# A change to a kernel

A Trainium2 kernel in Tile for eight cores. Each change is traced through the code before it is run; then its result is given, and at the end why.

## The inputs

From the reference program:

~~~python
D_MODEL = 1024
BATCH = 1
SEQ = 128
DEPTH = 1
DEC_BATCH = 1
DEC_SEQ = 1024
PAST_LEN = 128
GRID_W = 64
N_HEADS = 16
HEAD_DIM = 64
D_RWKV = N_HEADS * HEAD_DIM
D_CONV = D_MODEL
CONV_W = 3
D_DECAY_LORA = 64
D_AAA_LORA = 64
D_GATE_LORA = 128
D_FF = 4 * D_MODEL
N_BRANCH = 2
D_IN_PROJ = 3 * D_RWKV + 2 * D_DECAY_LORA + 2 * D_AAA_LORA + D_GATE_LORA + 3 * D_CONV + N_BRANCH * D_MODEL
EPS = 1e-6
LNX_EPS = 64e-5
kernel_name = 'bidir_rwkv7_shortconv_flow_step'
_drawn_inputs = setup_float32
def setup_float32(seed: int = 0) -> dict:
    key = jax.random.key(0)
    ks = jax.random.split(key, 32)
    def nrm(i, shape, scale):
        return scale * jax.random.normal(ks[i], shape, dtype=jnp.float32)
    st_shape = (DEC_BATCH, DEPTH, N_HEADS, HEAD_DIM, HEAD_DIM)
    return {
        'x_prompt': nrm(0, (BATCH, SEQ, D_MODEL), 1.0),
        'x_sample': nrm(1, (DEC_BATCH, DEC_SEQ, D_MODEL), 1.0),
        'state_rwkv_fwd': nrm(2, st_shape, 0.5),
        'state_rwkv_bwd': nrm(3, st_shape, 0.5),
        'c': nrm(4, (DEC_BATCH, D_MODEL), 1.0),
        'c_ctx': nrm(5, (D_MODEL,), 1.0),
        'norm1_g': 1.0 + nrm(6, (DEPTH, D_MODEL), 0.05),
        'norm2_g': 1.0 + nrm(7, (DEPTH, D_MODEL), 0.05),
        'w_ada': nrm(8, (DEPTH, D_MODEL, 6 * D_MODEL), 0.5 * D_MODEL ** -0.5),
        'b_ada': nrm(9, (DEPTH, 6 * D_MODEL), 0.02),
        'w_in': nrm(10, (DEPTH, D_MODEL, D_IN_PROJ), D_MODEL ** -0.5),
        'w0': -1.0 + nrm(11, (DEPTH, 2, D_RWKV), 0.3),
        'w2': nrm(12, (DEPTH, 2, D_DECAY_LORA, D_RWKV), 0.1),
        'a0': nrm(13, (DEPTH, 2, D_RWKV), 0.1),
        'a2': nrm(14, (DEPTH, 2, D_AAA_LORA, D_RWKV), 0.5 * D_AAA_LORA ** -0.5),
        'g2': nrm(15, (DEPTH, D_GATE_LORA, D_RWKV), D_GATE_LORA ** -0.5),
        'k_k': 0.85 + nrm(16, (DEPTH, D_RWKV), 0.05),
        'k_a': 1.0 + nrm(17, (DEPTH, D_RWKV), 0.05),
        'r_k': nrm(18, (DEPTH, N_HEADS, HEAD_DIM), 0.1),
        'lnx_w': 1.0 + nrm(19, (DEPTH, D_RWKV), 0.05),
        'lnx_b': nrm(20, (DEPTH, D_RWKV), 0.02),
        'conv_w': nrm(21, (DEPTH, CONV_W, D_CONV), CONV_W ** -0.5),
        'w_pa': nrm(22, (DEPTH, D_RWKV, D_MODEL), D_RWKV ** -0.5),
        'w_pb': nrm(23, (DEPTH, D_CONV, D_MODEL), D_CONV ** -0.5),
        'w_o': nrm(24, (DEPTH, D_MODEL, D_MODEL), D_MODEL ** -0.5),
        'w_ff1': nrm(25, (DEPTH, D_MODEL, D_FF), D_MODEL ** -0.5),
        'w_ff2': nrm(26, (DEPTH, D_FF, D_MODEL), D_FF ** -0.5),
        'final_norm_g': 1.0 + nrm(27, (D_MODEL,), 0.05),
    }
def setup_float32(seed=0):
    import zlib
    import numpy as np
    out = dict(_drawn_inputs(seed))
    spreads = {}
    factors = {'state_rwkv_fwd': 8.0,
     'state_rwkv_bwd': 8.0,
     'k_k': 22.925,
     'lnx_w': 8.0,
     'lnx_b': 42.744,
     'norm2_g': 3.048}
    for name, (base, spread) in spreads.items():
        noise = np.random.default_rng([zlib.crc32(name.encode()), seed]).standard_normal(out[name].shape)
        drawn = base * np.exp(spread * noise) if base else spread * noise
        out[name] = __import__('jax').numpy.asarray(drawn.astype(out[name].dtype))
    for name, factor in factors.items():
        out[name] = (out[name] * factor).astype(out[name].dtype)
    return out
def setup_inputs():
    return {k: jnp.asarray(v).astype(jnp.bfloat16) for k, v in setup_float32(0).items()}
~~~

## The kernel

This version passes the check below. Parts that the changes do not touch are left out, as marked.

~~~python
import math
from contextlib import ExitStack
import ml_dtypes
import numpy as np
from concourse import bass, mybir
from concourse.kernels.custom_comms.mesh import (
    tile_mesh_allgather_device,
    tile_mesh_alltoall_device,
)
BF = mybir.dt.bfloat16
F32 = mybir.dt.float32
AF = mybir.ActivationFunctionType
ALU = mybir.AluOpType
GROUPS = [list(range(8))]
AXES = ("core_a", "core_b", "hbm")
C0 = 0.5 * math.exp(-0.5)
# ... lines 17 to 24 stand in the diff
        "b_ada": (None, AXES),
        "w0": (None, None, AXES),
        "w2": (None, None, None, AXES),
        "a0": (None, None, AXES),
        "a2": (None, None, None, AXES),
        "g2": (None, None, AXES),
        "k_k": (None, AXES),
        "k_a": (None, AXES),
        "r_k": (None, AXES, None),
        "lnx_w": (None, AXES),
        "lnx_b": (None, AXES),
        "conv_w": (None, None, AXES),
    }
def _constants():
    i = np.arange(64)
    row, col = np.meshgrid(i, i, indexing="ij")
    parts, where, at = [], {}, 0
# ... lines 42 to 48 left out
    put("ident", np.eye(128))
# ... lines 50 to 65 left out
def kernel(tc, ins, outs):
# ... lines 67 to 69 left out
    with es:
        main = es.enter_context(tc.sbuf_pool(name="main", bufs=1))
        class Region:
            def __init__(self, lo, hi):
                self.at, self.hi = lo, hi
            def tile(self, shape, dt, name):
                n = int(np.prod(shape[1:])) * (4 if dt == F32 else 2)
                n = (n + 31) // 32 * 32
                t = main.tile(shape, dt, name=name, tag=name, offset=self.at)
                self.at += n
                assert self.at <= self.hi, (name, self.at, self.hi)
                return t
        A0, B0, C0_, P0, END = 0, 65536, 65536 + 49152, 65536 + 49152 + 65536, 212800
        sb = Region(P0, END)
        se = Region(A0, B0)
        sx = Region(B0, C0_)
        pz = es.enter_context(tc.psum_pool(name="pz", bufs=2))
# ... lines 87 to 90 left out
        def wps(shape, dt=F32):
            return pw.tile(shape, dt, tag="w", name="wps")
        def cps(shape, dt=F32):
            return pc.tile(shape, dt, tag="c", name="cps")
        pid = sync.partition_id()
        cnp, cw = _constants()
        cdram = nc.inline_tensor(cnp, name="consts")
        cst = sb.tile([128, cnp.shape[1]], BF, name="cst")
        def K(name):
# ... lines 100 to 106 stand in the diff
        epsl = sb.tile([128, 1], F32, name="epsl")
# ... lines 108 to 117 stand in the diff
        start = ExitStack()
        start.enter_context(tc.manual_schedule(engines={ET_.SP, ET_.PE, ET_.DVE, ET_.Activation}))
        zero = se.tile([128, 512], BF, name="zero")
        dve.memset(zero[:], 0.0)
        for _ in range(10):
            pwarm = zps([128, 512])
            pe.matmul(pwarm[:], lhsT=zero[:, 0:128], rhs=zero[:], start=True, stop=True)
        dve.memset(eps6[:], 1e-6)
# ... lines 126 to 134 stand in the diff
        def vload(eng, half, name, ap, n):
            eng.dma_start(out=vrow[half][at[half] : at[half] + n, :], in_=ap)
            rows[name] = 32 * half + at[half]
            at[half] += n
        def by128(ap):
            return ap.rearrange("(a b) -> a b", b=128)
        w2s = sb.tile([128, 128], BF, name="w2s")
        a2s = sb.tile([128, 128], BF, name="a2s")
        g2s = sb.tile([128, 128], BF, name="g2s")
        stl = sb.tile([128, 2, 64], BF, name="stl")
# ... lines 145 to 196 stand in the diff
            pe.transpose(pv[:, 0:n], vrow[half][:, :], ident[0:n, 0:n])
            dve.tensor_copy(vec[:, 32 * half : 32 * half + n], pv[:, 0:n])
# ... lines 199 to 205 stand in the diff
        dve.tensor_tensor(
            out=sc[:].rearrange("p k c -> p c k"),
            in0=cth[:].rearrange("p (c k) -> p c k", c=2),
            in1=vec[:, 0:16].rearrange("p (c k) -> p c k", c=2),
            op=ALU.mult,
        )
        pm = zps([128, 6, 2])
        for t in range(6):
            for kt in range(8):
# ... lines 215 to 240 stand in the diff
        sh1, sc1, gt1, sh2, sc2, gt2 = [modall[:, 8 * j : 8 * j + 8, :] for j in range(6)]
        m1 = sb.tile([128, 8, 2], F32, name="m1")
        m2 = sb.tile([128, 8, 2], F32, name="m2")
        g1h = sb.tile([128, 8, 2], F32, name="g1h")
        dve.scalar_tensor_tensor(out=m1[:], in0=sc1, scalar=1.0, in1=V("g1", 0, 8).unsqueeze(2).to_broadcast([128, 8, 2]), op0=ALU.add, op1=ALU.mult)
        tok = [slice(0, 128), slice(128, 144)]
        def modulate(eng, out, in_, kt, s):
            if eng is act:
# ... lines 249 to 267 stand in the diff
        lo_at = sb.at
        loall = sb.tile([128, 8, 3, 144], BF, name="loall")
        def low_rank():
            pl = wps([128, 3, 144])
            for j in range(3):
# ... lines 273 to 280 stand in the diff
                loall[:].rearrange("p r j t -> p r (j t)"),
                lo[:].rearrange("p j t -> p (j t)"),
                "R p f -> S p R f",
                replica_groups=GROUPS,
            )
            dve.tensor_copy(wz[3][:, 0, 0:1], lo[:, 2, 0:1])
# ... lines 287 to 301 stand in the diff
        kT = r_base.tile([128, 1152], BF, name="kT")
        kkn = r_base.tile([128, 1152], BF, name="kkn")
        vT = r_base.tile([128, 1152], BF, name="vT")
        upad = r_conv.tile([128, 16, 66], BF, name="upad")
        ppad = r_conv.tile([128, 130], BF, name="ppad")
        cvo = r_conv.tile([128, 1152], BF, name="cvo")
        kk0 = r_kk.tile([128, 1152], BF, name="kk0")
        kks = r_kk.tile([128, 1152], BF, name="kks")
# ... lines 310 to 322 stand in the diff
        cgs = r_hi.tile([128, 8, 3, 144], BF, name="cgs")
        kds_at = r_hi.at
        kds = r_hi.tile([128, 1152], BF, name="kds")
        gout = r_hi.tile([128, 1152], BF, name="gout")
        ccz = sb.tile([128, 1152], BF, name="ccz")
        cgr_at = sb.at
        cgr = sb.tile([128, 8, 3, 144], BF, name="cgr")
        xa_at = sb.at
        xa = sb.tile([128, 8, 144], BF, name="xa")
        xar = sb.tile([128, 8, 144], BF, name="xar")
        Pm = Region(B0 + 18432, B0 + 18432 + 6144).tile([128, 36, 64], BF, name="Pm")
# ... lines 334 to 350 left out
        def zpieces(g, evac):
            def piece(r0, n):
                ps = zps([128, 2, 144])
                for kt in range(8):
                    pe.matmul(ps[:], lhsT=wz[g][:, kt, :], rhs=xall[:, r0 : r0 + n, kt, :], start=kt == 0, stop=kt == 7)
                evac(r0, n, ps)
            return [lambda r0=r0: piece(r0, 2) for r0 in (0, 2, 4, 6)]
        def sview(t, r0, n):
            a = r0 * 128 + (128 if r0 >= 4 else 0)
            return t[:, a : a + n * 128].rearrange("p (r t) -> p r t", r=n)
        def pview(t, r0, n):
            return t[:, 512 + r0 * 16 : 512 + (r0 + n) * 16].rearrange("p (r t) -> p r t", r=n)
        def ev_copy(dst):
            def ev(r0, n, ps):
                act.activation(sview(dst, r0, n), ps[:, 0:n, 0:128], AF.Copy)
                act.activation(pview(dst, r0, n), ps[:, 0:n, 128:144], AF.Copy)
            return ev
        tanhs = []
        def ev_copy_dve(dst):
            def ev(r0, n, ps):
                dve.tensor_copy(sview(dst, r0, n), ps[:, 0:n, 0:128])
                dve.tensor_copy(pview(dst, r0, n), ps[:, 0:n, 128:144])
            return ev
        def ev_gate(j):
            def ev(r0, n, ps):
                tanhs.append(act.activation(cgs[:, r0 : r0 + n, j, :], ps[:, 0:n, :], AF.Tanh, scale=0.5))
            return ev
        def ev_u(r0, n, ps):
            dve.tensor_tensor(out=sview(ccz, r0, n), in0=ps[:, 0:n, 0:128], in1=sview(ccz, r0, n), op=ALU.mult)
            dve.tensor_tensor(out=pview(ccz, r0, n), in0=ps[:, 0:n, 128:144], in1=pview(ccz, r0, n), op=ALU.mult)
        def ev_cb(r0, n, ps):
            dve.tensor_tensor(out=cgs[:, r0 : r0 + n, 0, 0:128], in0=ps[:, 0:n, 0:128], in1=sview(cvo, r0, n), op=ALU.mult)
            dve.tensor_tensor(out=cgs[:, r0 : r0 + n, 0, 128:144], in0=ps[:, 0:n, 128:144], in1=pview(cvo, r0, n), op=ALU.mult)
# ... lines 384 to 390 left out
        def conv_tap(j):
# ... lines 392 to 397 left out
            dve.tensor_tensor(out=cvo[:], in0=cvo[:], in1=kds[:], op=ALU.add)
        def w3(name):
            return ins[name][0].rearrange("(a p) m -> p a m", p=128)
        wpb = Region(C0_ - 16384, C0_).tile([128, 8, 1024], BF, name="wpb")
        wpa = Region(B0, B0 + 16384).tile([128, 8, 1024], BF, name="wpa")
        wo = Region(B0 + 16384, B0 + 32768).tile([128, 8, 1024], BF, name="wo")
        wf1 = [Region(A0 + 8192 * kt, B0).tile([128, 4096], BF, name=f"wf1_{kt}") for kt in range(8)]
        wf2 = [Region(C0_ + 8192 * i, P0).tile([128, 4, 1024], BF, name=f"wf2_{i}") for i in range(8)]
        def mm1152(lhsT, rhs_sample, rhs_prompt):
            for i in range(2):
                a = wps([128, 512])
                pe.matmul(a[:], lhsT=lhsT, rhs=rhs_sample(i), start=True, stop=True)
                yield a, slice(640 * i, 640 * i + 512)
            b = wps([128, 128])
# ... lines 412 to 420 left out
                loall[rows_, :, j, 128:144],
            )
        hw0 = sb.tile([128, 4], F32, name="hw0")
        dve.tensor_scalar(out=hw0[:, 0:2], in0=V("w0", 0, 2), scalar1=0.5, scalar2=None, op0=ALU.mult)
        dve.tensor_scalar(out=hw0[:, 2:4], in0=V("a0", 0, 2), scalar1=0.5, scalar2=None, op0=ALU.mult)
        kah = sb.tile([128, 2], F32, name="kah")
        dve.tensor_scalar(out=kah[:, 0:1], in0=V("k_a"), scalar1=0.5, scalar2=None, op0=ALU.mult)
        dve.tensor_scalar(out=kah[:, 1:2], in0=V("k_a"), scalar1=-0.5, scalar2=1.0, op0=ALU.mult, op1=ALU.add)
# ... lines 429 to 454 stand in the diff
            dve.tensor_tensor(out=AR[d][:, :, 0, :], in0=ch(kkn), in1=ET[:, :, o : o + 64], op=ALU.mult)
            dve.tensor_tensor(out=Bc[d][:], in0=ch(bch), in1=EN[:], op=ALU.mult)
            dve.tensor_tensor(out=AR[d][:, :, 1, :], in0=ch(rT), in1=ET[:, :, 1:65], op=ALU.mult)
            dve.tensor_tensor(out=Kc[d][:], in0=ch(kd[d]), in1=EN[:], op=ALU.mult)
        halfspan = [[(0, 10, 0), (20, 28, 10)], [(10, 20, 8), (28, 36, 0)]]
        unit = [None] * 36
        uof = {}
# ... lines 462 to 476 left out
        def st_AM(u, n, part):
            d, c0 = unit[u]
            src = (Bc, Kc)[part][d]
            p = wps([128, 4, 2, 64])
# ... lines 481 to 486 left out
            else:
                act.activation(out, p[:, 0:n, :, :], AF.Copy)
# ... lines 489 to 491 left out
        def st_T(u0, u1):
            n = u1 - u0
            d, s0 = unit[u0]
            p = wps([128, 2, 5, 64], BF)
            for i in range(n):
                for j, src in ((0, Bc[d]), (1, Kc[d])):
                    for h in range(2):
                        q = quad(h)
                        pe.transpose(p[q, j, i, :], src[q, s0 + i, :], ident[q, q])
            dve.tensor_copy(BK[:, :, u0:u1, :], p[:, :, 0:n, :])
            p2 = wps([128, 5, 64], BF)
            for i in range(n):
                for h in range(2):
                    q = quad(h)
                    pe.transpose(p2[q, i, :], AR[d][q, s0 + i, 0, :], ident[q, q])
            act.activation(At[:, u0:u1, :], p2[:, 0:n, :], AF.Copy)
        def st_Z0(a, b):
# ... lines 509 to 511 left out
            dve.tensor_tensor(out=Zm[:, a:b, :], in0=Zm[:, a:b, :], in1=K("eye2").unsqueeze(1).to_broadcast([128, n, 64]), op=ALU.add)
        def st_X0(u0, u1):
            n = u1 - u0
            p = wps([128, 5, 64], BF)
            for i in range(n):
                for h in range(2):
                    q = quad(h)
                    pe.transpose(p[q, i, :], Zm[q, u0 + i, :], ident[q, q])
            act.activation(Xm[:, u0:u1, :], p[:, 0:n, :], AF.Copy)
# ... lines 521 to 526 left out
        def st_P(u0, u1, m):
            d = unit[u0][0]
            n = u1 - u0
            p = wps([128, 5, 32])
# ... lines 531 to 541 left out
        def st_XZ(u0, u1, m):
            d = unit[u0][0]
            n = u1 - u0
            last = m == LEVELS[-1]
            pz_ = wps([128, 5, 32])
# ... lines 547 to 549 left out
            if not last:
                px = wps([128, 5, 32])
                pairmm(lambda q: px[q, 0:n, :], lambda q: ident[q, q], lambda q: half(Xm[q, u0:u1, :], m, d), True, False)
# ... lines 553 to 555 left out
                act.activation(half(Xm[:, u0:u1, :], m, d), blocks(px[:, 0:n, :], m), AF.Copy)
# ... lines 557 to 559 left out
            dve.tensor_tensor(out=zc, in0=blocks(pz_[:, 0:n, :], m), in1=zc, op=ALU.add)
        def st_AkV(u0, u1):
            n = u1 - u0
            p = wps([128, 5, 64])
# ... lines 564 to 566 left out
            act.activation(AkV[:, u0:u1, :], p[:, 0:n, :], AF.Copy)
        def st_GH(u0, u1):
            n = u1 - u0
            p = wps([128, 5, 64])
# ... lines 571 to 573 left out
            act.activation(Gt[:, u0:u1, :], p[:, 0:n, :], AF.Copy, scale=-1.0)
            p2 = wps([128, 5, 64])
# ... lines 576 to 578 left out
            act.activation(Hm[:, u0:u1, :], p2[:, 0:n, :], AF.Copy)
        def st_MN(u0, u1):
            n = u1 - u0
            p = wps([128, 5, 64])
# ... lines 583 to 585 left out
            dve.tensor_tensor(out=MT[:, u0:u1, :], in0=p[:, 0:n, :], in1=K("eye2").unsqueeze(1).to_broadcast([128, n, 64]), op=ALU.add)
            p2 = wps([128, 5, 64])
# ... lines 588 to 592 left out
        def st_RG(u0, u1):
            n = u1 - u0
            d, s0 = unit[u0]
            p = wps([128, 5, 64])
            pairmm(lambda q: p[q, 0:n, :], lambda q: ident[q, q], lambda q: AR[d][q, s0 : s0 + n, 1, :], True, False)
# ... lines 598 to 600 left out
            act.activation(RG[:, u0:u1, :], p[:, 0:n, :], AF.Copy)
        def bonus_in():
            dve.tensor_tensor(out=kds[:], in0=kd[0][:], in1=kd[1][:], op=ALU.add)
            dve.tensor_tensor(out=kds[:], in0=kds[:], in1=rT[:], op=ALU.mult)
            dve.tensor_scalar(out=kds[:], in0=kds[:], scalar1=V("r_k"), scalar2=None, op0=ALU.mult)
# ... lines 606 to 608 left out
        def do_gout():
            for p, s in mm1152(g2s[:], lambda i: loall[:, 4 * i : 4 * i + 4, 2, 0:128], loall[:, :, 2, 128:144]):
                act.activation(gout[:, s], p[:], AF.Copy)
        def vtm():
            for c0 in (0, 10):
                p = wps([128, 8, 64])
                for c in range(c0, c0 + 8):
                    pairmm(lambda q: p[q, c - c0, :], lambda q: ch(vT)[q, c, :], lambda q: K("proj")[q, q])
                act.activation(Vt[:, c0 : c0 + 8, :], p[:], AF.Copy)
            p = wps([128, 2, 64], BF)
            for c in (8, 9):
                for h in range(2):
                    q = quad(h)
                    pe.transpose(p[q, c - 8, :], ch(vT)[q, c, :], ident[q, q])
            dve.tensor_copy(Vt[:, 8:10, :], p[:])
        def chain(d, c, s_in, s_out):
# ... lines 625 to 627 left out
            dve.scalar_tensor_tensor(out=s_out, in0=p[:], scalar=PC[:, u : u + 1], in1=Nm[:, u, :], op0=ALU.mult, op1=ALU.add)
        def state_in(d, c):
            if c < 16:
                return sst[:, c if d == 0 else 15 - c, d, :]
            first = 16 + d
            return None if c == first else Nm[:, uc(d, first), :]
        def run_y(tag, chunks, views, gviews):
            n = len(chunks)
            w = n * 64
            p = wps([128, 8, 64])
# ... lines 638 to 655 left out
            if not centred:
                wkv = r_ln.tile([128, w], BF, name=f"wkv{tag}")
                act.activation(wkv[:], py, AF.Copy)
                yield
                pj = wps([128, 512])
                pe.matmul(pj[:, 0:w], lhsT=K("proj"), rhs=wkv[:], start=True, stop=True)
                py = pj[:, 0:w]
            act.activation(ysq[:], py, AF.Square)
            yield
            pv_ = wps([128, 512])
            pe.matmul(pv_[:, 0:w], lhsT=K("blk"), rhs=ysq[:], start=True, stop=True)
            with tc.issue_after(third.ins):
                act.activation(lrs[:], pv_[:, 0:w], AF.Ln, bias=epsl[:], scale=1.0 / 64)
            act.activation(lrs[:], lrs[:], AF.Exp, scale=-0.5)
# ... lines 670 to 672 left out
            eng.tensor_scalar(out=yc[:], in0=yc[:], scalar1=V("lw"), scalar2=V("lb"), op0=ALU.mult, op1=ALU.add)
            y3 = yc[:].rearrange("p (a t) -> p a t", a=len(views))
            for a, (sl, o) in enumerate(zip(views, gviews)):
                eng.tensor_tensor(out=y3[:, a, :], in0=y3[:, a, :], in1=bon[:, sl], op=ALU.add)
# ... lines 677 to 684 left out
        def new_states():
            pst = cps([128, 2, 64], BF)
            for d in range(2):
                for h in range(2):
                    q = quad(h)
                    pe.transpose(pst[q, d, :], sst[q, 19, d, :], ident[q, q])
            r_so = Region(kds_at, kds_at + 2304)
# ... lines 692 to 694 left out
            tile_mesh_allgather_device(
                tc, sog[:].rearrange("p r d k -> p r (d k)"), so[:].rearrange("p d k -> p (d k)"), "R p f -> S p R f", replica_groups=GROUPS
# ... lines 697 to 703 left out
        def pb_steps():
            for j0, n in ((0, 3), (3, 3), (6, 2)):
                ps = zps([128, 3, 144])
                for j in range(j0, j0 + n):
                    for kt in range(8):
                        pe.matmul(ps[:, j - j0, :], lhsT=wpb[:, kt, j * 128 : j * 128 + 128], rhs=cgr[:, kt, 0, :], start=kt == 0, stop=kt == 7)
                        if kt % 2:
                            yield
                dve.scalar_tensor_tensor(out=tb[:, j0 : j0 + n, :], in0=cgr[:, j0 : j0 + n, 2, :], scalar=1.0, in1=ps[:, 0:n, :], op0=ALU.add, op1=ALU.mult)
        def run(pieces):
# ... lines 714 to 724 stand in the diff
            for p, s in mmflat(K("blk"), kks):
                with tc.issue_after(second.ins):
# ... lines 727 to 735 stand in the diff
            prep_c(0)
            zc = zpieces(3, ev_copy(ccz)) + zpieces(6, ev_gate(1))
# ... lines 738 to 744 stand in the diff
            prep_c(1)
            st_Z0(0, 10)
            bonus_in()
            run(zc[0:2])
            st_T(0, 5)
            st_T(5, 10)
            run(zc[2:4])
            run(am(20, 28, 0) + am(20, 28, 1))
            run(zc[4:6])
            st_X0(0, 5)
            st_X0(5, 10)
            run(am(10, 20, 0))
            run(zc[6:])
            st_Z0(10, 20)
            run(am(10, 20, 1))
            st_T(10, 15)
            st_T(15, 20)
            def levels(groups, fill):
                for m in LEVELS:
                    for g in groups:
                        st_P(*g, m)
                    if fill:
                        run(fill.pop(0))
                    for g in groups:
                        st_XZ(*g, m)
                    if fill:
                        run(fill.pop(0))
                for f in fill:
                    run(f)
# ... lines 774 to 777 left out
            zg = zpieces(7, ev_gate(2)) + zpieces(4, ev_u)
            run(of(st_X0, *early[2:]))
# ... lines 780 to 794 left out
            with tc.issue_after(tanhs[-1].ins):
                third = act.preload_act_table_set(ln_exp)
            more = zpieces(5, ev_cb)
            p0 = cps([128, 2, 64])
            for d in range(2):
                pairmm(lambda q: p0[q, d, :], lambda q: stl[q, d, :], lambda q: K("proj")[q, q])
# ... lines 801 to 809 left out
            f1 = ins["w_ff1"][0].rearrange("(a p) m -> p a m", p=128)
# ... lines 811 to 814 left out
            def gates_out():
                tile_mesh_alltoall_device(
                    tc, cgr[:].rearrange("p r j t -> p r (j t)"), cgs[:].rearrange("p r j t -> p r (j t)"), replica_groups=GROUPS
# ... lines 818 to 839 left out
            run(of(st_GH, *later[0:2]) + of(st_MN, *later[0:2]) + steps(7) + of(st_GH, *later[2:4]) + steps(8) + of(st_MN, *later[2:4]))
# ... lines 841 to 850 left out
            def chunk_out(r0, r1):
                return xa[:, r0:r1, 0:128]
# ... lines 853 to 875 left out
            tile_mesh_alltoall_device(tc, xar[:], xa[:], replica_groups=GROUPS)
# ... lines 877 to 882 left out
        r_cg = Region(cgr_at, cgr_at + 6912)
        r_xa = Region(xa_at, xa_at + 2304)
        r_sq = Region(xa_at + 2304, xa_at + 4608)
        sh2b = sb.tile([128, 8, 2], BF, name="sh2b")
        dve.tensor_copy(sh2b[:], sh2)
        r_pa = Region(B0, B0 + 16384)
        r_o = Region(B0 + 16384, B0 + 32768)
        r_pb = Region(B0 + 32768, B0 + 49152)
        def proj(w, rhs, nk, ncol, ev):
            for j0 in range(0, ncol, 3):
# ... lines 893 to 897 left out
                ev(j0, n, ps[:, 0:n, :])
        def ev_a(j0, n, ps):
            dve.scalar_tensor_tensor(out=mT[:, j0 : j0 + n, :], in0=cgr[:, j0 : j0 + n, 1, :], scalar=1.0, in1=ps, op0=ALU.add, op1=ALU.mult)
            dve.tensor_tensor(out=mT[:, j0 : j0 + n, :], in0=mT[:, j0 : j0 + n, :], in1=tb[:, j0 : j0 + n, :], op=ALU.add)
# ... lines 902 to 904 left out
        def resid(dst, base, gate, then):
            def ev(j0, n, ps):
                for j in range(n):
                    for s in range(2):
                        dve.scalar_tensor_tensor(out=dst[:, j0 + j, tok[s]], in0=ps[:, j, tok[s]], scalar=gate[:, j0 + j, s : s + 1], in1=base[:, j0 + j, tok[s]], op0=ALU.mult, op1=ALU.add)
                act.activation(sq[:, j0 : j0 + n, :], dst[:, j0 : j0 + n, :], AF.Square)
                then(j0, n)
            return ev
        def rownorm(dst):
# ... lines 914 to 916 left out
            act.activation(dst[:], ps[:], AF.Ln, bias=eps6[:], scale=1.0 / 1024)
            act.activation(dst[:], dst[:], AF.Exp, scale=-0.5)
        y1 = r_cg.tile([128, 8, 144], BF, name="y1")
        def scaled(j0, n):
            for j in range(j0, j0 + n):
                act.activation(y1[:, j, tok[0]], x1[:, j, tok[0]], AF.Copy, scale=m2[:, j, 0:1])
                pool.tensor_scalar(out=y1[:, j, tok[1]], in0=x1[:, j, tok[1]], scalar1=m2[:, j, 1:2], scalar2=None, op0=ALU.mult)
        proj(lambda kt: wo[:, kt, :], lambda kt: mT[:, kt, :], 8, 8, resid(x1, xT, g1h, scaled))
# ... lines 925 to 927 left out
        for k0 in (0, 4):
            ks = slice(k0, k0 + 4)
            dve.tensor_tensor(out=xn2[:, ks, :], in0=y1[:, ks, :], in1=rs2[:].unsqueeze(1).to_broadcast([128, 4, 144]), op=ALU.mult)
            for s in range(2):
                v = xn2[:, ks, tok[s]]
                dve.tensor_tensor(out=v, in0=v, in1=sh2b[:, ks, s : s + 1].to_broadcast([128, 4, (128, 16)[s]]), op=ALU.add)
# ... lines 934 to 941 left out
        r_out = Region(A0, B0)
# ... lines 943 to 951 left out
        with tc.collective(replica_groups=GROUPS, shared_outs=[ysg[:], ypg[:], rsg[:]], sems=3) as cc:
            s_y, s_p, s_r = cc.sems
            sent = []
            def piece_out(j0, n):
                for j in range(j0, j0 + n):
                    act.activation(yT[:, j, :], x2[:, j, :], AF.Copy, scale=V("fng", j))
                po = wps([128, 4, 128], BF)
                for j in range(n):
                    pe.transpose(po[:, j, :], yT[:, j0 + j, 0:128], ident)
                cols = slice(128 * j0, 128 * (j0 + n))
                dve.tensor_copy(ys[:, cols], po[:, 0:n, :].rearrange("p k t -> p (k t)"))
                sent.append(cc.remote_dma_broadcast_einops(ysg[:, :, cols], ys[:, cols], remote_sem=s_y, repeat="R p f -> S p R f"))
# ... lines 964 to 969 left out
            act.activation(rsc[:], ps[:, 0:1], AF.Ln, bias=eps6[:], scale=1.0 / 1024)
            act.activation(rsc[:], rsc[:], AF.Exp, scale=-0.5)
            i_r = cc.remote_dma_broadcast_einops(rsg[:], rsc[:], remote_sem=s_r, repeat="R p f -> S p (R f)")
            act.activation(rsp[:], ps[:, 16:32], AF.Ln, bias=eps6[:], scale=1.0 / 1024)
            act.activation(rsp[:], rsp[:], AF.Exp, scale=-0.5)
            dve.tensor_tensor(out=yp[:], in0=yT[:, :, 128:144], in1=rsp[:].unsqueeze(1).to_broadcast([128, 8, 16]), op=ALU.mult)
            i_p = cc.remote_dma_broadcast_einops(
                ypg[:].rearrange("p r k t -> p r (k t)"), yp[:].rearrange("p k t -> p (k t)"), remote_sem=s_p, repeat="R p f -> S p R f"
            )
            cc.wait_inc(s_y, sum(sent), acquire=[ysg[:]])
            cc.wait_inc(s_r, i_r, acquire=[rsg[:]])
            cc.wait_inc(s_p, i_p, acquire=[ypg[:]])
        for r in range(8):
            sc_ = rsg[:, r : r + 1]
            if r % 3 == 2:
                act.activation(yo[:, r, :], ysg[:, r, :], AF.Copy, scale=sc_)
# ... lines 986 to 989 left out
        po2 = wps([128, 8, 128], BF)
        for kt in range(8):
            pe.transpose(po2[:, kt, :], ypk[:, kt, :, :].rearrange("p r t -> p (r t)"), ident)
        act.activation(yps[:], po2[:].rearrange("p k t -> p (k t)"), AF.Copy)
        sync.dma_start(out=outs[0][0], in_=yps[:])
~~~

## The check

Each version is built for the chip and then run in the instruction-level simulator with its race detector on. The run must end, and the outputs must be finite and agree with the reference within bounds. A version can fail by a data race, a semaphore race, a deadlock, NaN or inf, wrong values, a read of memory that it has not written, or a refusal by the build. The simulator fills memory that was never written with NaN and refuses most reads of bytes that still belong to an earlier tile. Tile gives a tile its slot at its first write; tiles of one tag take their slots in the order in which the code first writes them, while other ready work may be reordered; a deadlock over slots is found when the kernel is built.

## Change 1, to the kernel above

~~~diff
--- before.py
+++ after.py
@@ -17,8 +17,6 @@
 LEVELS = (2, 4, 8, 16, 32)
 def input_shard_spec():
     return {
-        "x_prompt": (None, AXES, None),
-        "x_sample": (None, AXES, None),
         "state_rwkv_fwd": (None, None, AXES, None, None),
         "state_rwkv_bwd": (None, None, AXES, None, None),
         "w_ada": (None, None, AXES),
@@ -100,7 +98,6 @@
             a, n = cw[name]
             return cst[:, a : a + n]
         xs = se.tile([128, 1024], BF, name="xs")
-        xp = se.tile([16, 1024], BF, name="xp")
         vrow = [sb.tile([n, 128], BF, name=f"vrow{i}") for i, n in enumerate((22, 36))]
         vec = sb.tile([128, 72], F32, name="vec")
         eps6 = sb.tile([128, 1], F32, name="eps6")
@@ -108,10 +105,11 @@
         xT = sb.tile([128, 8, 144], BF, name="xT")
         modall = sb.tile([128, 48, 2], F32, name="modall")
         fng = sb.tile([128, 8], F32, name="fng")
+        xpb = se.tile([128, 1024], BF, name="xpb")
+        xp = se.tile([16, 1024], BF, name="xp")
         wada = se.tile([128, 8, 768], BF, name="wada")
         wlo = se.tile([128, 8, 384], BF, name="wlo")
         xall = sx.tile([128, 8, 8, 144], BF, name="xall")
-        xhT = se.tile([128, 8, 144], BF, name="xhT")
         xno = se.tile([128, 8, 144], BF, name="xno")
         wz = [(sx if g < 7 else sb).tile([128, 8, 128], BF, name=f"wz{g}") for g in range(8)]
         ET_ = mybir.EngineType
@@ -126,9 +124,7 @@
         dve.memset(epsl[:], 64e-5)
         ln_exp = "natural_log_exp_and_others"
         first = act.preload_act_table_set(ln_exp)
-        sync.dma_start(out=xs[:], in_=ins["x_sample"][0])
-        act.dma_start(out=xp[:], in_=ins["x_prompt"][0])
-        sync.dma_start(out=cst[:], in_=cdram[:, :])
+        sync.dma_start(out=cst[:, 0:128], in_=cdram[:, 0:128])
         w_in3 = ins["w_in"][0].rearrange("(a p) m -> p a m", p=128)
         rows = {}
         at = [0, 0]
@@ -145,52 +141,35 @@
         vload(sync, 0, "c", by128(ins["c"][0]), 8)
         vload(pool, 0, "cx", by128(ins["c_ctx"][:]), 8)
         vload(act, 0, "b_ada", by128(ins["b_ada"][0]), 6)
-        sync.dma_start(out=wada[:], in_=ins["w_ada"][0].rearrange("(a p) m -> p a m", p=128))
-        vload(sync, 1, "g1", by128(ins["norm1_g"][0]), 8)
-        vload(sync, 1, "g2n", by128(ins["norm2_g"][0]), 8)
-        vload(sync, 1, "fng", by128(ins["final_norm_g"][:]), 8)
-        vload(sync, 1, "w0", ins["w0"][0], 2)
-        vload(sync, 1, "a0", ins["a0"][0], 2)
-        vload(sync, 1, "k_k", ins["k_k"][:, :], 1)
-        vload(sync, 1, "k_a", ins["k_a"][:, :], 1)
-        vload(sync, 1, "r_k", ins["r_k"][:].rearrange("o h k -> o (h k)"), 1)
+        wa = ins["w_ada"][0].rearrange("(a p) m -> p a m", p=128)
+        for h in range(2):
+            sync.dma_start(out=wada[:, :, 384 * h : 384 * h + 384], in_=wa[:, :, 384 * h : 384 * h + 384])
+        sync.dma_start(out=xs[:], in_=ins["x_sample"][0, bass.ds(pid * 128, 128), :])
+        sync.dma_start(out=xpb[:], in_=ins["x_prompt"][0])
+        sync.dma_start(out=xp[:], in_=ins["x_prompt"][0, bass.ds(pid * 16, 16), :])
+        vload(act, 1, "g1", by128(ins["norm1_g"][0]), 8)
+        vload(act, 1, "g2n", by128(ins["norm2_g"][0]), 8)
+        vload(act, 1, "fng", by128(ins["final_norm_g"][:]), 8)
+        vload(act, 1, "w0", ins["w0"][0], 2)
+        vload(act, 1, "a0", ins["a0"][0], 2)
+        vload(pool, 1, "k_k", ins["k_k"][:, :], 1)
+        vload(pool, 1, "k_a", ins["k_a"][:, :], 1)
+        vload(pool, 1, "r_k", ins["r_k"][:].rearrange("o h k -> o (h k)"), 1)
         vload(sync, 1, "lw", ins["lnx_w"][:, :], 1)
         vload(sync, 1, "lb", ins["lnx_b"][:, :], 1)
         vload(sync, 1, "cw", ins["conv_w"][0], 3)
-        sync.dma_start(out=w2s[:], in_=ins["w2"][0].rearrange("d l m -> (d l) m"))
-        sync.dma_start(out=a2s[:], in_=ins["a2"][0].rearrange("d l m -> (d l) m"))
-        sync.dma_start(out=g2s[:], in_=ins["g2"][0])
-        sync.dma_start(out=stl[:, 0, :], in_=ins["state_rwkv_fwd"][0, 0].rearrange("h v k -> (h v) k"))
-        sync.dma_start(out=stl[:, 1, :], in_=ins["state_rwkv_bwd"][0, 0].rearrange("h v k -> (h v) k"))
+        sync.dma_start(out=wlo[:], in_=w_in3[:, :, 3072:3456])
         def V(name, i=0, n=1):
             return vec[:, rows[name] + i : rows[name] + i + n]
         ident = K("ident")
-        ss = sb.tile([128, 2], F32, name="ss")
+        ss = sb.tile([128, 3], F32, name="ss")
         junk = se.tile([128, 1024], BF, name="junk")
-        junk2 = se.tile([16, 1024], BF, name="junk2")
-        dve.memset(ss[:], 1.0)
-        act.activation(junk[:], xs[:], AF.Square, accum_out=ss[:, 0:1])
-        dve.scalar_tensor_tensor(out=junk2[:], in0=xp[:], scalar=1.0, in1=xp[:], op0=ALU.mult, op1=ALU.mult, accum_out=ss[0:16, 1:2])
-        rs = sb.tile([128, 2], F32, name="rs")
-        with tc.issue_after(first.ins):
-            act.activation(rs[:], ss[:], AF.Ln, bias=eps6[:], scale=1.0 / 1024)
-        act.activation(rs[:], rs[:], AF.Exp, scale=-0.5)
         xsn = se.tile([128, 1024], BF, name="xsn")
         xpn = se.tile([16, 1024], BF, name="xpn")
-        dve.tensor_scalar(out=xsn[:], in0=xs[:], scalar1=rs[:, 0:1], scalar2=None, op0=ALU.mult)
-        dve.tensor_scalar(out=xpn[:], in0=xp[:], scalar1=rs[0:16, 1:2], scalar2=None, op0=ALU.mult)
-        def xpose(dst, a, b):
-            for k0 in (0, 4):
-                pt = wps([128, 4, 256], BF)
-                for k in range(4):
-                    kt = k0 + k
-                    pe.transpose(pt[:, k, 0:128], a[:, kt * 128 : kt * 128 + 128], ident)
-                    pe.transpose(pt[:, k, 128:144], b[:, kt * 128 : kt * 128 + 128], ident[0:16, 0:16])
-                if k0:
-                    act.activation(dst[:, k0 : k0 + 4, :], pt[:, :, 0:144], AF.Copy)
-                else:
-                    dve.tensor_copy(dst[:, k0 : k0 + 4, :], pt[:, :, 0:144])
-        xpose(xhT, xsn, xpn)
+        xb = se.tile([128, 8, 1024], BF, name="xb")
+        rs = sb.tile([128, 3], F32, name="rs")
+        rsall = sb.tile([128, 8], F32, name="rsall")
+        dve.memset(ss[:], 1.0)
         def vec_in(half):
             n = (22, 36)[half]
             pv = zps([128, 64], BF)
@@ -199,7 +178,8 @@
         vec_in(0)
         cth = sb.tile([128, 16], F32, name="cth")
         dve.tensor_scalar(out=cth[:], in0=vec[:, 0:16], scalar1=-1.0, scalar2=80.0, op0=ALU.mult, op1=ALU.min)
-        act.activation(cth[:], cth[:], AF.Exp)
+        with tc.issue_after(first.ins):
+            act.activation(cth[:], cth[:], AF.Exp)
         dve.tensor_scalar(out=cth[:], in0=cth[:], scalar1=1.0, scalar2=None, op0=ALU.add)
         dve.reciprocal(cth[:], cth[:])
         sc = sb.tile([128, 8, 2], BF, name="sc")
@@ -215,26 +195,37 @@
                 pe.matmul(pm[:, t, :], lhsT=wada[:, kt, t * 128 : t * 128 + 128], rhs=sc[:, kt, :], start=kt == 0, stop=kt == 7)
         mown = sb.tile([128, 6, 2], F32, name="mown")
         dve.tensor_tensor(out=mown[:], in0=pm[:], in1=V("b_ada", 0, 6).unsqueeze(2).to_broadcast([128, 6, 2]), op=ALU.add)
-        with tc.collective(replica_groups=GROUPS, shared_outs=[xall[:], modall[:]], sems=2) as cc:
+        act.activation(junk[:], xs[:], AF.Square, accum_out=ss[:, 0:1])
+        act.activation(xsn[:], xpb[:], AF.Square, accum_out=ss[:, 2:3])
+        dve.scalar_tensor_tensor(out=xpn[:], in0=xp[:], scalar=1.0, in1=xp[:], op0=ALU.mult, op1=ALU.mult, accum_out=ss[0:16, 1:2])
+        act.activation(rs[:], ss[:], AF.Ln, bias=eps6[:], scale=1.0 / 1024)
+        act.activation(rs[:], rs[:], AF.Exp, scale=-0.5)
+        act.preload_act_table_set("exp_and_others")
+        with tc.collective(replica_groups=GROUPS, shared_outs=[modall[:], rsall[:]], sems=2) as cc:
             r0, r1 = cc.sems
-            ix = sum(
-                cc.remote_dma_broadcast_einops(xall[:, :, k0 : k0 + 4, :], xhT[:, k0 : k0 + 4, :], remote_sem=r0, repeat="R p k t -> S p R k t")
-                for k0 in (0, 4)
+            im = cc.remote_dma_broadcast_einops(
+                modall[:].rearrange("p (r t) c -> p r (t c)", r=8), mown[:].rearrange("p t c -> p (t c)"), remote_sem=r0, repeat="R p f -> S p R f"
             )
-            im = cc.remote_dma_broadcast_einops(
-                modall[:].rearrange("p (r t) c -> p r (t c)", r=8), mown[:].rearrange("p t c -> p (t c)"), remote_sem=r1, repeat="R p f -> S p R f"
-            )
-            cc.wait_inc(r0, ix, acquire=[xall[:]])
-            cc.wait_inc(r1, im, acquire=[modall[:]])
+            ir = cc.remote_dma_broadcast_einops(rsall[:], rs[:, 0:1], remote_sem=r1, repeat="R p f -> S p (R f)")
+            cc.wait_inc(r0, im, acquire=[modall[:]])
+            cc.wait_inc(r1, ir, acquire=[rsall[:]])
         zbase = [0, 1024, 2048, 4480, 5504, 3456, 6528, 7552]
-        dve.tensor_copy(wlo[:, 0, 0:2], mown[:, 0, :])
         def wzload(g):
             sync.dma_start(out=wz[g][:], in_=w_in3[:, :, bass.ds(pid * 128 + zbase[g], 128)])
-        sync.dma_start(out=wlo[:], in_=w_in3[:, :, 3072:3456])
-        for g in (1, 0, 2):
-            wzload(g)
+        dve.tensor_copy(wz[1][:, 0, 0:2], mown[:, 0, :])
+        wzload(1)
+        for b in range(8):
+            sync.dma_start(out=xb[:, b, :], in_=ins["x_sample"][0, b * 128 : b * 128 + 128, :])
+            if b == 3:
+                wzload(0)
+                sync.dma_start(out=w2s[:], in_=ins["w2"][0].rearrange("d l m -> (d l) m"))
+                sync.dma_start(out=a2s[:], in_=ins["a2"][0].rearrange("d l m -> (d l) m"))
+        sync.dma_start(out=cst[:, 128:], in_=cdram[:, 128:])
+        wzload(2)
+        sync.dma_start(out=g2s[:], in_=ins["g2"][0])
+        sync.dma_start(out=stl[:, 0, :], in_=ins["state_rwkv_fwd"][0, 0].rearrange("h v k -> (h v) k"))
+        sync.dma_start(out=stl[:, 1, :], in_=ins["state_rwkv_bwd"][0, 0].rearrange("h v k -> (h v) k"))
         vec_in(1)
-        xpose(xT, xs, xp)
         start.close()
         order_sp = ExitStack()
         order_sp.enter_context(tc.manual_schedule(engines={ET_.SP}))
@@ -249,19 +240,43 @@
                 act.activation(out, in_, AF.Identity, scale=m1[:, kt, s : s + 1], bias=sh1[:, kt, s : s + 1])
             else:
                 eng.tensor_scalar(out=out, in0=in_, scalar1=m1[:, kt, s : s + 1], scalar2=sh1[:, kt, s : s + 1], op0=ALU.mult, op1=ALU.add)
-        def mod_all(r0, r1):
+        dve.tensor_scalar(out=xsn[:], in0=xs[:], scalar1=rs[:, 0:1], scalar2=None, op0=ALU.mult)
+        dve.tensor_scalar(out=xpn[:], in0=xp[:], scalar1=rs[0:16, 1:2], scalar2=None, op0=ALU.mult)
+        dve.tensor_scalar(out=xpb[:], in0=xpb[:], scalar1=rs[:, 2:3], scalar2=None, op0=ALU.mult)
+        def xpose(a, b, ev):
+            for k0 in (0, 4):
+                pt = wps([128, 4, 256], BF)
+                for k in range(4):
+                    kt = k0 + k
+                    pe.transpose(pt[:, k, 0:128], a[:, kt * 128 : kt * 128 + 128], ident)
+                    pe.transpose(pt[:, k, 128:144], b[:, kt * 128 : kt * 128 + 128], ident[0:16, 0:16])
+                ev(k0, pt)
+        def ev_own(k0, pt):
+            for k in range(4):
+                for s in range(2):
+                    modulate(act if s == 0 and k % 2 else dve, xno[:, k0 + k, tok[s]], pt[:, k, tok[s]], k0 + k, s)
+        def ev_raw(k0, pt):
+            if k0:
+                act.activation(xT[:, k0 : k0 + 4, :], pt[:, :, 0:144], AF.Copy)
+            else:
+                dve.tensor_copy(xT[:, k0 : k0 + 4, :], pt[:, :, 0:144])
+        def x_prompt():
+            pt = wps([128, 8, 128], BF)
             for kt in range(8):
-                v = xall[:, r0:r1, kt, tok[0]]
-                modulate((dve, act, dve, act, dve, act, dve, pool)[kt], v, v, kt, 0)
-                if r0 == 0:
-                    v = xall[:, :, kt, tok[1]]
-                    modulate(dve, v, v, kt, 1)
-        for kt in range(8):
-            for s in range(2):
-                modulate(act if s == 0 and kt >= 4 else dve, xno[:, kt, tok[s]], xhT[:, kt, tok[s]], kt, s)
-        mod_all(0, 3)
-        mod_all(3, 6)
-        mod_all(6, 8)
+                pe.transpose(pt[:, kt, :], xpb[:, kt * 128 : kt * 128 + 128], ident)
+            for kt in range(8):
+                modulate(dve, xall[:, :, kt, tok[1]], pt[:, kt, :].rearrange("p (r t) -> p r t", r=8), kt, 1)
+        def x_pair(r0):
+            for r in (r0, r0 + 1):
+                (dve if r % 2 == 0 else pool).tensor_scalar(out=xb[:, r, :], in0=xb[:, r, :], scalar1=rsall[:, r : r + 1], scalar2=None, op0=ALU.mult)
+            for k0 in (0, 4):
+                pt = wps([128, 4, 2, 128], BF)
+                for k in range(4):
+                    for i in range(2):
+                        kt = k0 + k
+                        pe.transpose(pt[:, k, i, :], xb[:, r0 + i, kt * 128 : kt * 128 + 128], ident)
+                for k in range(4):
+                    modulate((dve, act, dve, act, dve, act, dve, dve)[k0 + k], xall[:, r0 : r0 + 2, k0 + k, tok[0]], pt[:, k, :, :], k0 + k, 0)
         dve.scalar_tensor_tensor(out=m2[:], in0=sc2, scalar=1.0, in1=V("g2n", 0, 8).unsqueeze(2).to_broadcast([128, 8, 2]), op0=ALU.add, op1=ALU.mult)
         dve.tensor_scalar(out=g1h[:], in0=gt1, scalar1=0.5, scalar2=None, op0=ALU.mult)
         lo = sb.tile([128, 3, 144], BF, name="lo")
@@ -273,8 +288,8 @@
                 for kt in range(8):
                     pe.matmul(pl[:, j, :], lhsT=wlo[:, kt, j * 128 : j * 128 + 128], rhs=xno[:, kt, :], start=kt == 0, stop=kt == 7)
             act.activation(lo[:, 0, :], pl[:, 0, :], AF.Tanh)
+            act.activation(lo[:, 2, :], pl[:, 2, :], AF.Tanh, scale=0.5)
             dve.tensor_copy(lo[:, 1, :], pl[:, 1, :])
-            last = act.activation(lo[:, 2, :], pl[:, 2, :], AF.Tanh, scale=0.5)
             dve.tensor_scalar(out=lo[:, 2, :], in0=lo[:, 2, :], scalar1=0.5, scalar2=0.5, op0=ALU.mult, op1=ALU.add)
             tile_mesh_allgather_device(
                 tc,
@@ -287,15 +302,16 @@
             for g in (3, 6, 7, 4, 5):
                 wzload(g)
             sync.dma_start(out=wpb[:], in_=w3("w_pb"))
-            return last
         r_base = Region(A0, A0 + 9216)
         r_conv = Region(A0, A0 + 9216)
         r_kk = Region(A0 + 9216, A0 + 18432)
         r_kk2 = Region(A0 + 9216, A0 + 18432)
-        r_bk = Region(A0 + 18432, A0 + 27648)
+        r_bk = Region(A0 + 18432, A0 + 23040)
+        r_bk1 = Region(A0 + 23040, A0 + 27808)
+        r_th1 = Region(A0 + 23040, A0 + 27808)
         r_ln = Region(A0 + 9216, A0 + 24576)
-        r_prep = Region(A0 + 27648, A0 + 51200)
-        r_hi = Region(A0 + 51200, B0)
+        r_prep = Region(A0 + 27808, A0 + 51264)
+        r_hi = Region(A0 + 51264, B0)
         r_lo = Region(lo_at, lo_at + 6912)
         sm = Region(C0_, P0)
         rT = r_base.tile([128, 1152], BF, name="rT")
@@ -310,13 +326,15 @@
         lnt = r_kk.tile([128, 1152], F32, name="lnt")
         At = r_kk2.tile([128, 36, 64], BF, name="At")
         Kc = [r_kk2.tile([128, 18, 64], BF, name=f"Kc{d}") for d in range(2)]
-        Bc = [r_bk.tile([128, 18, 64], BF, name=f"Bc{d}") for d in range(2)]
-        kd = [r_bk.tile([128, 1152], BF, name=f"kd{d}") for d in range(2)]
-        th1 = r_prep.tile([128, 18, 66], F32, name="th1")
+        Bc, kd = [None, None], [None, None]
+        for d, r in ((0, r_bk), (1, r_bk1)):
+            Bc[d] = r.tile([128, 18, 64], BF, name=f"Bc{d}")
+            kd[d] = r.tile([128, 1152], BF, name=f"kd{d}")
+        th1 = [r_prep.tile([128, 18, 66], F32, name="th10"), r_th1.tile([128, 18, 66], F32, name="th11")]
+        tha = [r_prep.tile([128, 1152], BF, name=f"tha{d}") for d in range(2)]
         cs = r_prep.tile([128, 18, 66], F32, name="cs")
         ET = r_prep.tile([128, 18, 66], BF, name="ET")
         EN = r_prep.tile([128, 18, 64], BF, name="EN")
-        tha = r_prep.tile([128, 1152], BF, name="tha")
         ag = r_prep.tile([128, 1152], BF, name="ag")
         bch = r_prep.tile([128, 1152], BF, name="bch")
         smk = r_hi.tile([128, 18, 66], BF, name="smk")
@@ -429,26 +447,26 @@
         pool.memset(smk[:], 1.0)
         pool.memset(smk[:, :, 0:1], 0.0)
         pool.memset(smk[:, :, 65:66], 0.0)
-        pool.memset(th1[:, :, 0:1], 0.0)
-        pool.memset(th1[:, :, 65:66], 0.0)
         pool.memset(Pm[:], 0.0)
         def lora_act(d):
             for p, s in lora_mm(w2s, d, 0):
-                act.activation(th1[:, s.start // 64 : s.stop // 64, 1:65], p[:].rearrange("p (c t) -> p c t", t=64), AF.Tanh, bias=hw0[:, d : d + 1], scale=0.5)
+                act.activation(th1[d][:, s.start // 64 : s.stop // 64, 1:65], p[:].rearrange("p (c t) -> p c t", t=64), AF.Tanh, bias=hw0[:, d : d + 1], scale=0.5)
             for p, s in lora_mm(a2s, d, 1):
-                act.activation(tha[:, s], p[:], AF.Tanh, bias=hw0[:, 2 + d : 3 + d], scale=0.5)
+                last = act.activation(tha[d][:, s], p[:], AF.Tanh, bias=hw0[:, 2 + d : 3 + d], scale=0.5)
+            return last
         def prep_a(d):
-            dve.tensor_scalar(out=th1[:, :, 1:65], in0=th1[:, :, 1:65], scalar1=1.0, scalar2=None, op0=ALU.add)
+            t = th1[d]
+            dve.tensor_scalar(out=t[:, :, 1:65], in0=t[:, :, 1:65], scalar1=1.0, scalar2=None, op0=ALU.add)
             f = lambda t: t[:].rearrange("p c t -> p (c t)")[:, :: (1 if d == 0 else -1)]
-            dve.tensor_tensor_scan(out=f(cs), data0=f(smk), data1=f(th1), initial=0.0, op0=ALU.mult, op1=ALU.add)
+            dve.tensor_tensor_scan(out=f(cs), data0=f(smk), data1=f(t), initial=0.0, op0=ALU.mult, op1=ALU.add)
             act.activation(ET[:], cs[:], AF.Exp, scale=-C0)
             act.activation(EN[:], cs[:, :, 1:65], AF.Exp, scale=C0)
             for u0, u1, s0 in halfspan[d]:
                 act.activation(PC[:, u0:u1], cs[:, s0 : s0 + u1 - u0, 64 if d == 0 else 1], AF.Exp, scale=-C0)
         def prep_b(d):
-            dve.tensor_scalar(out=ag[:], in0=tha[:], scalar1=kah[:, 0:1], scalar2=kah[:, 1:2], op0=ALU.mult, op1=ALU.add)
+            dve.tensor_scalar(out=ag[:], in0=tha[d][:], scalar1=kah[:, 0:1], scalar2=kah[:, 1:2], op0=ALU.mult, op1=ALU.add)
             dve.tensor_tensor(out=kd[d][:], in0=kT[:], in1=ag[:], op=ALU.mult)
-            dve.tensor_scalar(out=ag[:], in0=tha[:], scalar1=0.5, scalar2=0.5, op0=ALU.mult, op1=ALU.add)
+            dve.tensor_scalar(out=ag[:], in0=tha[d][:], scalar1=0.5, scalar2=0.5, op0=ALU.mult, op1=ALU.add)
         def prep_c(d):
             o = 2 * d
             dve.tensor_tensor(out=bch[:], in0=kkn[:], in1=ag[:], op=ALU.mult)
@@ -714,11 +732,24 @@
             for p in pieces:
                 p()
         with tc.manual_schedule(engines={mybir.EngineType.PE}):
-            lo_tanh = low_rank()
-            run(zpieces(1, ev_copy(kT)))
+            xpose(xs, xp, ev_raw)
+            xpose(xsn, xpn, ev_own)
+            x_prompt()
+            low_rank()
+            for d in range(2):
+                pool.memset(th1[d][:, :, 0:1], 0.0)
+                pool.memset(th1[d][:, :, 65:66], 0.0)
+            zk = zpieces(1, ev_copy(kT))
+            for i in range(4):
+                x_pair(2 * i)
+                zk[i]()
+            zr = zpieces(0, ev_copy_dve(rT))
+            lora_act(0)
+            zr.pop(0)()
             dve.tensor_scalar(out=kk0[:], in0=kT[:], scalar1=V("k_k"), scalar2=None, op0=ALU.mult)
             act.activation(kks[:], kT[:], AF.Square, scale=V("k_k"))
-            zr = zpieces(0, ev_copy_dve(rT))
+            lo_tanh = lora_act(1)
+            prep_a(0)
             zr.pop(0)()
             with tc.issue_after(lo_tanh.ins):
                 second = act.preload_act_table_set(ln_exp)
@@ -727,9 +758,6 @@
                     act.activation(lnt[:, s], p[:], AF.Ln)
             act.activation(lnt[:], lnt[:], AF.Exp, scale=-0.5)
             dve.scalar_tensor_tensor(out=kkn[:], in0=lnt[:], scalar=1e6, in1=kk0[:], op0=ALU.min, op1=ALU.mult)
-            zr.pop(0)()
-            lora_act(0)
-            prep_a(0)
             prep_b(0)
             run(zr)
             run(zpieces(2, ev_copy(vT)))
@@ -738,7 +766,6 @@
             zc.pop(0)()
             vtm()
             run(am(0, 10, 0))
-            lora_act(1)
             prep_a(1)
             run(am(0, 10, 1))
             prep_b(1)
~~~

### Trace

1. Hunks in order.
 - Shard spec: x_prompt and x_sample are no longer split.
 - Tiles: `xpb` is added, `xp` moves, `xhT` goes.
 - Start loads: `cst` in two parts, `wada` in halves, own rows through `pid`, vector loads spread over ACT, Pool and SP.
 - Norm: `ss` and `rs` get three columns; `xb`, `rsall` are new.
 - Collective: sends `modall` and `rsall`, not `xall`.
 - `xall` is now built locally by `x_prompt` and `x_pair`.
 - Regions: `r_bk` splits into `r_bk`, `r_bk1`, `r_th1`; `r_prep`, `r_hi` shift by up to 160 bytes.
 - `th1`, `tha` are per direction; the main sequence is reordered.

2. Inputs. Does an unlisted input arrive whole? `c`, `norm1_g` and `w_in` are not in the spec, and `w_in` is indexed with `pid * 128` up to its full width, so unlisted means replicated. `ins["x_sample"][0, bass.ds(pid * 128, 128), :]` gives 128 rows; for core 7 it ends at row 1024. `x_prompt` at `pid * 16` ends at 128. `pid` comes from `sync.partition_id()`, and these loads are on sync.

3. `se` bytes: xs 0–2048, xpb –4096, xp –6144, wada –18432, wlo –24576, xno –26880, zero –27904, junk –29952, xsn –32000, xpn –34048, xb (8·1024·2 = 16384) –50432. The limit is 65536, so it fits.

4. New regions. `th11` is 18·66·4 = 4752, padded to 4768: 23040–27808, exactly full. `Bc1` and `kd1` take 4608 of the same bytes. `r_prep`: 4768 + 2304·2 + 4768 + 2400 + 2304·3 = 23456, and 27808 + 23456 = 51264, exact. `r_hi`: smk 2400, cgs 6912, kds 2304, gout 2304 = 13920, ending at 65184 under 65536. `rsall` adds 32 bytes to `sb`; that total cannot be formed, because the width of `cst` is not printed.

5. `cst[:, 0:128]` is loaded first and `ident` is read at once by `vec_in(0)`. Is `ident` at column 0? `at` starts at 0 and `put("ident", np.eye(128))` is the first printed put; lines 42–48 are left out. The other constants (`K("blk")`, `K("proj")`, `eye2`) are read only after `cst[:, 128:]` in program order, so they get a dependency on that load.

6. Vector rows. Half 0: 8+8+6 = 22. Half 1: 8+8+8+2+2 = 28, then k_k, k_a, r_k to 31, lw, lb to 33, cw to 36. Every row is filled, and `rows` names follow code order whichever engine issues.

7. Norm. `dve.memset(ss[:], 1.0)` precedes the three accumulations, so rows 16–127 of column 1 hold 1.0 and Ln stays finite. `xsn` and `xpn` serve first as throwaway outputs, then are rewritten from `xs` and `xp`; Tile tracks those write-after-write pairs. `xpb` is scaled in place after its Square; source and destination coincide, so no shifted overlap arises. `rs` column 2 holds one value per prompt token, matching `xpb`'s partitions.

8. Manual order at the start on ACT, DVE, PE and SP: can two engines wait on each other? SP loads feed PE's `vec_in(0)`, then DVE `cth`, ACT Exp, DVE `sc`, PE `pm`, DVE `mown`. ACT's Squares need only loads. `dve.tensor_copy(wz[1][:, 0, 0:2], mown[:, 0, :])` holds SP's `wzload(1)` and the `xb` loads behind `mown`, whose inputs all came earlier on SP. No cycle arises.

9. Collective. `r0` gets only `im`, `r1` only `ir`; each wait takes its own amount. The `rsall` send has the form of the printed `rsg` one: a `[128, 1]` source with `S p (R f)`. Sender r fills column r, and `x_pair` scales block r with `rsall[:, r : r + 1]`; core r computed it from rows `r * 128`. Nothing else touches `rsall`, so no local write races the remote one.

10. Building `xall`. `x_prompt`: `pt[:, kt, :]` is 128 tokens split into 8×16, into `xall[:, :, kt, tok[1]]`. `x_pair(0)`, `(2)`, `(4)`, `(6)`: PSUM tile 4·2·128·2 = 2048 bytes, one bank; outputs `[128, 2, 128]` in rows r0 and r0+1. `zk[i]` reads rows 2i and 2i+1 after its pair. The Pool engine cannot touch PSUM, by the Trainium skill's PSUM page; does a modulate still use it? The tuple is now `(dve, act, dve, act, dve, act, dve, dve)`, and Pool only scales `xb` in SBUF. ACT and DVE both read a `pt` bank, the collision that page warns of; accesses of two engines to one bank of a tensor are serialised by Tile's tracking.

11. Overlaps. `rT` and `kT` cover xs, xpb, xp; both evacuations depend on `xall`, and those tiles' last readers precede them. `kd0`/`Bc0` cover wlo, read last in `low_rank`. `th11` covers wlo, xno and zero; its memsets follow `low_rank`. `th10` covers the end of zero, and junk, xsn and xpn; its memsets follow the transposes. `tha`, `cs`, `ET`, `EN`, `ag` and `bch` cover xb, read last in `x_pair(6)`; `lora_act(0)` comes after. `smk` starts at 51264, above xb's 50432, so its early memset meets nothing.

12. Could `kd1` take its bytes before `th11` is finished? `th11` is first written soon after `low_rank`; `kd[1]` needs `tha[1]` (behind the gather) and the second use of `ag`. `prep_a(1)`'s scan, the last reader of `th11`, does not depend on `kd1` or `Bc1`, so `kd1` waits and the wait ends.

13. `Bc1` now covers 23040–25344, where kd0 was, under `wf1_3` (from 24576) and the end of `r_ln`. Their writes are mostly in left-out lines. `r_ln` begins on `At`, which outlives `Bc`, since `At` is written in `st_T` beside the last reads of `Bc`. The `wf1` loads, lines 811–814, cannot be judged here.

14. `th1` edges: columns 0 and 65 are zeroed for both d; 1:65 comes from the tanh pieces, widths 512, 512 and 128. The scan reads all 66. `zr` has two pops and `run(zr)` takes two, as before. The ACT table: Tanh and Exp share `exp_and_others`; `second` waits for the last tanh of `lora_act(1)`, and the Ln on `lnt` follows `second`.

15. Weighing. No fault follows from a printed line. The riskiest new access is `th11` sharing bytes with `Bc1` and `kd1`, closed by `prep_a(1)` reading it before `prep_b(1)` writes, with sizes that fit exactly. What remains open is `ident` at column 0 and the unseen `wf1` loads. The forecast is a pass.

Verdict before the run: it passes the check (chance of passing: 77 in 100).

### Result

The version passed the check.

## Why change 1 passed

A near version deadlocked:

~~~text
concourse.bass_interp.DeadlockException: Deadlock detected!
Tile Pm_335 (needed by I-376, InstMemset from kernel.py::450) is waiting for a slot of tag 'Pm' (without tag= or offset=, a tile's tag is its name) of pool 'main' (bufs=1); live tiles on the bytes of that tag's free slots: wz0_124, wz1_125, wz2_126.
Tile kT_302 (needed by I-515, InstActivation from kernel.py::383) is waiting for a slot of tag 'kT' (without tag= or offset=, a tile's tag is its name) of pool 'main' (bufs=1); live tiles on the bytes of that tag's free slots: xp_119.
[cut]
~~~

From that version to this one:

~~~diff
--- before.py
+++ after.py
@@ -733,4 +733,5 @@
                 p()
         with tc.manual_schedule(engines={mybir.EngineType.PE}):
+            xpose(xs, xp, ev_raw)
             xpose(xsn, xpn, ev_own)
             x_prompt()
@@ -743,5 +744,4 @@
                 x_pair(2 * i)
                 zk[i]()
-            xpose(xs, xp, ev_raw)
             zr = zpieces(0, ev_copy_dve(rT))
             lora_act(0)
~~~

The place that could most easily have broken is the front of `r_base`. By the printed sizes `xp` occupies bytes 4096–6144 of region A0 and `kT` bytes 2304–4608, so 512 bytes are shared. `kT` gets its slot at its first write, the `ev_copy(kT)` in `zk[0]`, and only after `xp` is released. `xpose(xs, xp, ev_raw)` is the last code to read `xp`. It runs on PE, which `tc.manual_schedule(engines={mybir.EngineType.PE})` keeps in code order.

In this version it comes first, so `xp` is free before any `zk` piece. The near version had it after the `x_pair`/`zk` loop. Its message names exactly this: `kT` (I-515) waits with `xp_119` live on its bytes. The four `zk` pieces draw on `pz`, which has `bufs=2`. Likely the third piece waits for a PSUM slot that only the blocked copy frees, and PE never reaches the transpose. The lines of `zps` are not printed, so that link is inferred.

`Pm` waiting on `wz0`, `wz1` and `wz2` is a consequence: its 4608 bytes cover `wz0`, `wz1` and the first 512 bytes of `wz2`, and pieces that are stalled or come after them still need those weights.

Of the deciding rule, the slot at first write is stated in the check above, PE's code order is in the code, and the wait of `kT` on `xp` is in the message.

On a chip. No chip run of this version is shown, and a pass in the simulator leaves that open.

The trace in hindsight. Step 8 is false in two clauses. The inputs of `mown` did not all come on SP: `b_ada` is loaded by `vload(act, 0, "b_ada", ...)` and `c_ctx` by `vload(pool, 0, "cx", ...)`. ACT's Squares also need more than loads, since their `accum_out` columns follow `dve.memset(ss[:], 1.0)`. Those instructions stand earlier in the code, so the conclusion that the start block has no cycle is unharmed. The deciding step is step 11: "those tiles' last readers precede them". The recount agrees: `xp` 4096–6144 against `kT` 2304–4608. The other reason in that step, that the evacuations "depend on `xall`", holds in the near version too and would not have prevented the deadlock; the PE order does, and neither that order nor `bufs=2` was quoted there. Step 8 looked for cycles only in the start block, and step 15 named `th11` as the riskiest access instead.

Step 5 (`ident` at column 0) and step 13 (the `wf1` loads) rested on left-out lines. The pass settles both for the checker only.

To carry over. When a change moves a block within a manually ordered engine and tiles share bytes by offset, check that the old tile's last reader on that engine comes before any work that waits on the new tile's first write, counting the PSUM slots that this work needs.
